# A change to a kernel

A Trainium2 kernel in Tile. Each change is traced through the code before it is run; then its result is given, and at the end why.

## The inputs

From the reference program:

~~~python
D_MODEL = 2048
BATCH = 1
SEQ = 512
DEPTH = 1
HEAD_DIM = 128
A_Q_HEADS = 8
A_KV_HEADS = 2
A_GROUP = A_Q_HEADS // A_KV_HEADS
WINDOW = 128
A_BLOCK = 128
B_HEADS = 8
GRID_W = 64
WIN_H = 8
WIN_W = 16
Q_COL_BLOCK = 16
K_COL_SPAN = Q_COL_BLOCK + WIN_W
D_FF = 5632
CONV_W = 3
ROPE_THETA = 10000.0
EPS = 1e-6
NEG = -1e30
A_Q_DIM = A_Q_HEADS * HEAD_DIM
A_KV_DIM = A_KV_HEADS * HEAD_DIM
B_DIM = B_HEADS * HEAD_DIM
IN_SPLITS = [A_Q_DIM, A_KV_DIM, A_KV_DIM, B_DIM, B_DIM, B_DIM, D_MODEL, D_MODEL]
IN_COLS = sum(IN_SPLITS)
kernel_name = "hybrid_window_gqa_natten_convglu"
_drawn_inputs = setup_inputs
def setup_inputs(seed: int = 0) -> dict:
    key = jax.random.key(seed)
    ks = jax.random.split(key, 20)
    f32 = jnp.float32
    def nrm(k, shape, scale):
        return jax.random.normal(k, shape, f32) * scale
    L = DEPTH
    return {
        "x": jax.random.normal(ks[0], (BATCH, SEQ, D_MODEL), f32),
        "norm_mix": 1.0 + nrm(ks[1], (L, D_MODEL), 0.02),
        "w_in": nrm(ks[2], (L, D_MODEL, IN_COLS), D_MODEL ** -0.5),
        "a_q_norm": 1.0 + nrm(ks[3], (L, HEAD_DIM), 0.02),
        "a_k_norm": 1.0 + nrm(ks[4], (L, HEAD_DIM), 0.02),
        "a_sink": nrm(ks[5], (L, A_Q_HEADS), 0.5),
        "b_q_norm": 1.0 + nrm(ks[6], (L, HEAD_DIM), 0.02),
        "b_k_norm": 1.0 + nrm(ks[7], (L, HEAD_DIM), 0.02),
        "b_rpb": nrm(ks[8], (L, B_HEADS, 2 * WIN_H - 1, 2 * WIN_W - 1), 0.1),
        "w_branch_a": nrm(ks[9], (L, A_Q_DIM, D_MODEL), A_Q_DIM ** -0.5),
        "w_branch_b": nrm(ks[10], (L, B_DIM, D_MODEL), B_DIM ** -0.5),
        "w_out": nrm(ks[11], (L, D_MODEL, D_MODEL), D_MODEL ** -0.5),
        "norm_ffn": 1.0 + nrm(ks[12], (L, D_MODEL), 0.02),
        "w_up": nrm(ks[13], (L, D_MODEL, 2 * D_FF), D_MODEL ** -0.5),
        "conv_w": nrm(ks[14], (L, CONV_W, 2 * D_FF), CONV_W ** -0.5),
        "conv_b": nrm(ks[15], (L, 2 * D_FF), 0.01),
        "w_down": nrm(ks[16], (L, D_FF, D_MODEL), D_FF ** -0.5),
    }
def setup_inputs(seed=0):
    import zlib
    import numpy as np
    out = dict(_drawn_inputs(seed))
    spreads = {}
    factors = {'norm_mix': 8.0,
     'a_q_norm': 8.0,
     'a_k_norm': 8.0,
     'a_sink': 8.0,
     'b_q_norm': 8.0,
     'b_k_norm': 8.0,
     'b_rpb': 6.726,
     'norm_ffn': 3.904,
     'conv_b': 7.769}
    for name, (base, spread) in spreads.items():
        noise = np.random.default_rng([zlib.crc32(name.encode()), seed]).standard_normal(out[name].shape)
        drawn = base * np.exp(spread * noise) if base else spread * noise
        out[name] = __import__('jax').numpy.asarray(drawn.astype(out[name].dtype))
    for name, factor in factors.items():
        out[name] = (out[name] * factor).astype(out[name].dtype)
    return out
~~~

## The kernel

This version passes the check below. Parts that the changes do not touch are left out, as marked.

~~~python
import math
from collections import deque
from contextlib import ExitStack
from functools import partial
import concourse.bass as bass
import concourse.tile as tile
from concourse import mybir
from concourse.masks import make_identity
from concourse._compat import with_exitstack
F32 = mybir.dt.float32
F32R = mybir.dt.float32r
AF = mybir.ActivationFunctionType
ALU = mybir.AluOpType
AX = mybir.AxisListType
PSUM = bass.MemoryType.PSUM
P = 128
D = 2048
S = 512
NT = S // P
KD = D // P
D_FF = 5632
HD = 128
EPS = 1e-6
ISQ = 1.0 / math.sqrt(HD)
KEPT = (("gffn", 16), ("conv_w", 264), ("conv_b", 88))
SMALLS = (("gqb", 1), ("gkb", 1), ("sink", 8), ("gqa", 128), ("gka", 128),
          ("cos", 256), ("sin", 256), ("mask_a", 384), ("mask_b", 112))
N_SLOTS, N_P, N_TR, AHEAD = 56, 8, 4, 400
ATTENTION_RATE, RATE = 1.25, 3
UP_EARLY = (0, 1)
READY = (2, 4, 6, 9, 12, 15, 16, 16)
C_QA, C_KVA, C_QB, C_KB, C_VB, C_GA, C_GB = 0, 1024, 1536, 2560, 3584, 4608, 6656
@with_exitstack
def trunk_kernel(
    ctx: ExitStack,
    tc: tile.TileContext,
    x_t, w_in, w_branch_a, w_branch_b, w_out, w_up, w_down,
    norm_mix, small_in, bias_b,
    out,
):
    nc = tc.nc
    pool = lambda name, bufs, **kw: ctx.enter_context(tc.tile_pool(name=name, bufs=bufs, **kw))
    const = pool("const", 1)
    big = pool("big", 1)
    tmp = pool("tmp", 1)
    small = pool("small", 4)
    pool("edge", 1, side="right").tile([P, 8], F32, tag="edge", name="edge")
    wst_ctx, att_ctx = ExitStack(), ExitStack()
    wst = wst_ctx.enter_context(
        tc.tile_pool(name="wst", bufs=3, side="right", reuse_waits="tile"))
    attp = lambda name, bufs, **kw: att_ctx.enter_context(tc.tile_pool(name=name, bufs=bufs, **kw))
    att = attp("att", 1)
    banks = {
        "mm": attp("pmm", 4, space=PSUM),
        "tr": attp("ptr", N_TR, space=PSUM),
    }
    def slot(dt=F32):
        return big.tile([P, S], dt, tag="s", name="s", bufs=N_SLOTS)
    def scratch():
        return tmp.tile([P, S], F32, tag="t", name="t", bufs=4)
    def bank(tag):
        return banks[tag].tile([P, S], F32, tag=tag, name=tag)
    def dma(dst, src):
        tc.keep_in_program_order(nc.sync.dma_start(dst, src))
    def mm(o, l, r, start, stop):
        nc.tensor.matmul(o, l, r, start=start, stop=stop, skip_group_check=True)
    gmix = const.tile([P, KD], F32, tag="gmix", name="gmix")
    dma(gmix, norm_mix)
    warm = const.tile([P, 1], F32, tag="warm", name="warm")
    nc.vector.memset(warm, 0.0)
    nc.scalar.activation(warm, warm, AF.Square)
    ident = const.tile([P, P], F32, tag="ident", name="ident")
    make_identity(nc, ident)
    mhalf = const.tile([P, 16], F32, tag="mhalf", name="mhalf")
    nc.gpsimd.memset(mhalf, -0.5)
    ones = const.tile([P, P], F32, tag="ones", name="ones")
    nc.gpsimd.memset(ones, 1.0)
    nsink = const.tile([P, 8], F32, tag="nsink", name="nsink")
    n_kept = sum(width for _, width in KEPT)
    smalls = const.tile([P, n_kept], F32, tag="smalls", name="smalls")
    masks = att.tile([P, small_in.shape[1] - n_kept], F32, tag="masks", name="masks")
    part = {}
    for held, names in ((smalls, KEPT), (masks, SMALLS)):
        at = 0
        for name, width in names:
            part[name] = held[:, at:at + width]
            at += width
    gffn, gqb, gkb, mb = part["gffn"], part["gqb"], part["gkb"], part["mask_b"]
    gqa, gka, sink_s, ma, cb = part["gqa"], part["gka"], part["sink"], part["mask_a"], part["conv_b"]
    cw = part["conv_w"].rearrange("p (f w) -> p f w", w=3)
    cos_s = part["cos"].rearrange("p (t f) -> p t f", t=NT)
    sin_s = part["sin"].rearrange("p (t f) -> p t f", t=NT)
    def load_smalls():
        dma(smalls, small_in[:, :n_kept])
        dma(masks, small_in[:, n_kept:])
        nc.vector.tensor_scalar(nsink, sink_s, -1.0, None, op0=ALU.mult)
    steps, units, queue = [], [], deque()
    at = {"load": 0, "sums": 0, "prep": 0, "use": 0, "early": 0}
    def step(layout, w, cols, acts, evac, k0=0, nk=KD, before=None, pre=None, post=None, rate=RATE):
        width = sum(n for _, n in cols)
        kpb = 1024 // width
        steps.append(partial(
            run_step, layout, kpb, width, nk, acts, evac, before, pre, post, rate))
        for k in range(0, nk, kpb):
            units.append(Plain(w, k0 + k, kpb, cols))
    class Plain:
        def __init__(self, w, k, kpb, cols):
            self.w, self.k, self.kpb, self.cols = w, k, kpb, cols
        def load(self, pieces=1):
            kpb = self.kpb
            self.raw = wst.tile([P, 1024], F32, tag="raw", name="raw", bufs=3)
            view, c0 = self.raw.rearrange("p (a n) -> p a n", a=kpb), 0
            for c, n in self.cols:
                for a in range(0, kpb, kpb // pieces):
                    b = a + kpb // pieces
                    dma(
                        view[:, a:b, c0:c0 + n],
                        self.w[(self.k + a) * P:(self.k + b) * P, c:c + n].rearrange(
                            "(a p) n -> p a n", p=P))
                c0 += n
        def prep(self, pieces=1):
            self.load(pieces)
            hi = wst.tile([P, 1024], F32R, tag="hi", name="hi", bufs=2)
            lo = wst.tile([P, 1024], F32R, tag="lo", name="lo", bufs=2)
            n = 1024 // pieces
            for c in range(0, 1024, n):
                nc.scalar.copy(hi[:, c:c + n], self.raw[:, c:c + n])
                nc.vector.tensor_tensor(
                    lo[:, c:c + n], self.raw[:, c:c + n], hi[:, c:c + n].bitcast(F32),
                    ALU.subtract)
            self.hi = hi.rearrange("p (a n) -> p a n", a=self.kpb)
            self.lo = lo.rearrange("p (a n) -> p a n", a=self.kpb)
    def prep_to(n, **kw):
        for u in units[at["prep"]:n + 1]:
            if isinstance(u, Product) and "w" not in ffn:
                return
            u.prep(**kw)
            at["prep"] += 1
    def advance():
        prep_to(at["use"] + 1)
        while at["sums"] < len(twins) and twins[at["sums"]].first <= at["use"] + 2:
            if "f" not in ffn:
                return
            twins[at["sums"]].sums()
            at["sums"] += 1
        while at["load"] < len(twins) and twins[at["load"]].first <= at["use"] + 4:
            if at["early"] < len(early):
                break
            twins[at["load"]].load()
            at["load"] += 1
        make_early()
    def next_unit():
        u = units[at["use"]]
        at["use"] += 1
        return u
    def run_queued(n):
        with tc.high_priority(offset=AHEAD):
            for _ in range(min(n, len(queue))):
                queue.popleft()()
    def run_step(layout, kpb, width, nk, acts, evac, before, pre, post, rate):
        if pre:
            pre()
        outs = width // P if layout == "f" else NT
        ps = [bank("mm") for _ in range(outs)]
        for kb in range(nk // kpb):
            if before:
                before(kb)
            u = next_unit()
            hi, lo = u.hi, u.lo
            advance()
            run_queued(int((kb + 1) * rate) - int(kb * rate))
            for o in range(outs):
                for a in range(kpb):
# ... lines 174 to 181 left out
                    mm(dst, lh, rh, k == 0, False)
                    mm(dst, lh, rl, False, False)
                    mm(dst, ll, rh, False, k == nk - 1)
        for o in range(outs):
            evac(o, ps[o])
        if post:
            post()
    last = {}
    def split(src, alloc=slot, g=None):
        hi, lo = alloc(F32R), alloc(F32R)
        if g is None:
            nc.scalar.copy(hi, src)
            nc.vector.tensor_tensor(lo, src, hi.bitcast(F32), ALU.subtract)
        else:
            last["act"] = nc.scalar.activation(hi, src, AF.Copy, scale=g).ins
            last["dve"] = nc.vector.scalar_tensor_tensor(
                lo, src, g, hi.bitcast(F32), op0=ALU.mult, op1=ALU.subtract).ins
        return hi, lo
    def rs_from(ss, n, count):
        nc.vector.tensor_scalar(ss, ss, 1.0 / count, EPS, op0=ALU.mult, op1=ALU.add)
        nc.gpsimd.tensor_tensor(ss, ss, mhalf[:, :n], ALU.pow)
    def square_sum(name, k, src):
        if k == 0:
            sq = sums[name] = tmp.tile([P, S], F32, tag="sq", name="sq", bufs=1)
            nc.scalar.activation(sq, src, AF.Square)
        else:
            one = scratch()
            nc.scalar.activation(one, src, AF.Square)
            nc.vector.tensor_tensor(sums[name], sums[name], one, ALU.add)
    def row_factor(name):
        sq, b = sums[name], bank("tr" if "tr" in banks else "mm")
        for t in range(NT):
            nc.tensor.matmul(b[:, t:t + 1], sq[:, t * P:(t + 1) * P], ones[:, :1],
                             start=True, stop=True)
        rs = const.tile([P, NT], F32, tag="rs" + name, name="rs")
        nc.vector.tensor_scalar(rs, b[:, :NT], 1.0 / D, EPS, op0=ALU.mult, op1=ALU.add)
        nc.gpsimd.tensor_tensor(rs, rs, mhalf[:, :NT], ALU.pow)
        for t in range(NT):
            dg = scratch()[:, :P]
            nc.vector.tensor_scalar(dg, ident, rs[:, t:t + 1], None, op0=ALU.mult)
            nc.tensor.matmul(b[:, t * P:(t + 1) * P], ones, dg, start=True, stop=True)
        row = const.tile([P, S], F32, tag="row", name="row")
        nc.scalar.copy(row, b)
        return rs, row
    hT, h2T, rows, sums = [], [], {}, {}
    xt, squared = [], []
    def load_xT(n):
        for k in range(len(xt), len(xt) + n):
            xt.append(slot())
            dma(xt[k], x_t[k * P:(k + 1) * P])
    def first_loads():
        load_xT(1)
        hT.append(split(xt[0], g=gmix[:, :1]))
        prep_to(0, pieces=2)
        load_xT(1)
        prep_to(1)
        load_xT(4)
    def split_hT(kb):
        done = len(hT)
        for k in range(done, READY[kb]):
            hT.append(split(xt[k], g=gmix[:, k:k + 1]))
        load_xT(min(READY[min(kb + 3, 7)] , KD) - len(xt))
        if kb == 5:
            load_smalls()
        with tc.issue_after(last["act"]), tc.issue_after(last["dve"]):
            for k in range(len(squared), done):
                squared.append(square_sum("m", k, xt[k]))
        if kb == 7:
            rows["rs"], rows["m"] = row_factor("m")
    def head_square(ps, nh, t, sums):
        raw = att.tile([P, 4, HD], F32, tag="qr", name="qr", bufs=5)
        nc.scalar.activation(raw[:, :nh], ps[:, :nh * HD].rearrange("p (h d) -> p h d", d=HD),
                             AF.Copy, scale=rows["rs"][:, t:t + 1])
        sq = scratch().rearrange("p (h d) -> p h d", d=HD)
        nc.scalar.activation(sq[:, :nh], raw[:, :nh], AF.Square)
        rs = sums[:, t, :nh]
        nc.vector.tensor_reduce(rs, sq[:, :nh], AX.X, ALU.add)
        rs_from(rs, nh, HD)
        return raw
    def head_norm(raw, nh, t, sums):
        nc.vector.tensor_tensor(
            raw[:, :nh], raw[:, :nh],
            sums[:, t, :nh].unsqueeze(2).to_broadcast([P, nh, HD]), ALU.mult)
    def rotary(raw, nh, g, t):
        nc.vector.tensor_tensor(
            raw[:, :nh], raw[:, :nh], g.unsqueeze(1).to_broadcast([P, nh, HD]), ALU.mult)
        r4 = raw.rearrange("p h (two f) -> p h two f", two=2)[:, :nh]
        a = scratch().rearrange("p (h two f) -> p h two f", two=2, f=HD // 2)[:, :nh]
        b = scratch().rearrange("p (h two f) -> p h two f", two=2, f=HD // 2)[:, :nh]
        cs = cos_s[:, t].unsqueeze(1).unsqueeze(1).to_broadcast([P, nh, 2, HD // 2])
        sn = sin_s[:, t].unsqueeze(1).unsqueeze(1).to_broadcast([P, nh, 2, HD // 2])
        nc.vector.tensor_tensor(a, r4, cs, ALU.mult)
        nc.vector.tensor_tensor(b, r4, sn, ALU.mult)
        nc.vector.tensor_tensor(r4[:, :, 0], a[:, :, 0], b[:, :, 1], ALU.subtract)
        nc.vector.tensor_tensor(r4[:, :, 1], a[:, :, 1], b[:, :, 0], ALU.add)
    def heads_T(tiles, h, g=None, grid=False):
        b = bank("tr")
        bv = b.rearrange("p (j r c) -> p r j c", j=4, r=8)
        for t in range(NT):
            o = bv[:, 2 * t:2 * t + 2] if grid else b[:, t * P:(t + 1) * P]
            nc.tensor.transpose(o, tiles[t][:, h], ident)
        return split(b, g=g)
    def row_heads(cols, nh, rotate, finish, on_evac=None, then=(), **kw):
        tiles, sums, res = [None] * NT, small.tile([P, NT, 4], F32, tag="rq", name="rq", bufs=3), [None] * nh
        def evac(t, ps):
            if on_evac:
                on_evac(t, ps)
            tiles[t] = head_square(ps, nh, t, sums)
        def rows_of(t):
            head_norm(tiles[t], nh, t, sums)
            if rotate is not None:
                rotary(tiles[t], nh, rotate, t)
        def head(h):
            res[h] = finish(tiles, h)
        def post():
            queue.extend(partial(rows_of, t) for t in range(NT))
            queue.extend(partial(head, h) for h in range(nh))
            queue.extend(then)
        step("t", w_in, cols, hT, evac, post=post, rate=ATTENTION_RATE, **kw)
        return res
    def split_rows(vh, vl, ps, rs):
        nc.scalar.activation(vh, ps, AF.Copy, scale=rs)
        nc.vector.scalar_tensor_tensor(
            vl, ps, rs, vh.bitcast(F32), op0=ALU.mult, op1=ALU.subtract)
    def v_b(pair):
        raws, res = [], [None] * 2
        def evac(m, ps):
            v = att.tile([P, S], F32, tag="v", name="v", bufs=4)
            nc.scalar.copy(
                v.rearrange("p (j r c) -> p j r c", j=4, r=8),
                ps.rearrange("p (r j c) -> p j r c", j=4, r=8))
            raws.append(v)
        def head(h):
            v = raws[h].rearrange("p (j r c) -> p j r c", j=4, r=8)
            nc.vector.tensor_tensor(
                v, v, rows["m"].rearrange("p (r j c) -> p j r c", j=4, r=8), ALU.mult)
            b = bank("tr")
            for j in range(4):
                nc.tensor.transpose(
                    b[:, j * P:(j + 1) * P], raws[h][:, j * P:(j + 1) * P], ident)
            res[h] = split(b)
        step("f", w_in, [(C_VB + pair * 256, 256)], hT, evac,
             post=lambda: queue.extend(partial(head, h) for h in range(2)),
             rate=ATTENTION_RATE)
        return res
    def kq_b(pair, v):
        def finish(tiles, h):
            return heads_T(tiles, h, gqb if h < 2 else gkb, grid=True)
        def run(i):
            behind(attention_b(pair * 2 + i, res[i], res[2 + i], v[i]))
        res = row_heads(
            [(C_QB + pair * 256, 256), (C_KB + pair * 256, 256)], 4, None, finish,
            then=[partial(run, 0), partial(run, 1)] + [behind] * (pair == 3))
    def kv_a(**kw):
        vh, vl = [], []
        def evac_v(t, ps):
            if t % 2 == 0:
                vh.append(slot(F32R))
                vl.append(slot(F32R))
            half = slice((t % 2) * 256, (t % 2) * 256 + 256)
            split_rows(vh[-1][:, half], vl[-1][:, half], ps[:, 256:], rows["rs"][:, t:t + 1])
        k = row_heads([(C_KVA, 512)], 2, gka, heads_T, on_evac=evac_v, **kw)
        return k, (vh, vl)
    def q_a(half, k, v):
        def run(i):
            behind(attention_a(half * 4 + i, res[i], k, v))
        res = row_heads([(C_QA + half * 512, 512)], 4, gqa, heads_T,
                        then=[partial(run, i) for i in range(4)])
    pending = []
    def behind(finish=None):
        if pending:
            pending.pop()()
        if finish:
            pending.append(finish)
    def attention(dst, q, k, v_at, add_bias, sink_h=None, grid=False):
        nm = small.tile([P, 4], F32, tag="nm", name="nm")
        sm = small.tile([P, 4], F32, tag="sm", name="sm")
        pr, spans = [], []
        for j in range(4):
# ... lines 361 to 368 left out
            s = att.tile([P, 384], F32, tag="p", name="p", bufs=N_P)
# ... lines 370 to 379 left out
        if sink_h is not None:
            es = small.tile([P, 4], F32, tag="es", name="es")
            nc.scalar.activation(es, nm, AF.Exp, bias=sink_s[:, sink_h:sink_h + 1])
            nc.vector.tensor_tensor(sm, sm, es, ALU.add)
        rc = small.tile([P, 4], F32, tag="rc", name="rc")
# ... lines 385 to 389 left out
    def attention_out(dst, pr, spans, v_at, grid):
        acc = bank("tr")
        for kt in range(4):
# ... lines 393 to 399 left out
            ph = att.tile([P, 384], F32R, tag="ph", name="ph", bufs=2)
            pl = att.tile([P, 384], F32R, tag="pl", name="pl", bufs=2)
# ... lines 402 to 408 left out
        res = att.tile([P, S], F32, tag="o", name="o", bufs=2)
# ... lines 410 to 416 left out
    def attention_b(h, q, k, v):
        bias = att.tile([P, 384], F32, tag="bias", name="bias", bufs=2)
        dma(bias, bias_b[:, h * 384:(h + 1) * 384])
        def add_bias(j, k0, n, ps, s):
            off = (k0 - j + 1) * P
            m0, nt = ((0, 2), (32, 3), (32, 3), (80, 2))[j]
            nc.vector.scalar_tensor_tensor(
                s, ps, ISQ, bias[:, off:off + n], op0=ALU.mult, op1=ALU.add)
            s4 = s.rearrange("p (i r c) -> p i r c", i=nt, c=16)
            msk = mb[:, m0:m0 + nt * 16].rearrange("p (i c) -> p i c", c=16)
            nc.vector.tensor_tensor(
                s4, s4, msk.unsqueeze(2).to_broadcast([P, nt, 8, 16]), ALU.add)
        return attention(
            out_b[h], q, k,
            lambda kt: (v[0][:, kt * P:(kt + 1) * P], v[1][:, kt * P:(kt + 1) * P]),
            add_bias, grid=True)
    def attention_a(h, q, k, v):
        g = h // 4
        def add_bias(j, k0, n, ps, s):
            off = (k0 - j + 1) * P
            nc.vector.scalar_tensor_tensor(
                s, ps, ISQ, ma[:, off:off + n], op0=ALU.mult, op1=ALU.add)
        def v_at(kt):
            c = (kt % 2) * 256 + g * P
            return v[0][kt // 2][:, c:c + P], v[1][kt // 2][:, c:c + P]
        return attention(out_a[h], q, k[g], v_at, add_bias, sink_h=h)
    dram = pool("dram", 1, space=bass.MemoryType.DRAM)
    out_a = [dram.tile([P, S], F32, name=f"out_a{h}") for h in range(8)]
    out_b = [dram.tile([P, S], F32, name=f"out_b{h}") for h in range(8)]
    ka, va = kv_a(before=split_hT, pre=first_loads)
    q_a(0, ka, va)
    v = v_b(0)
    q_a(1, ka, va)
    for pair in range(4):
        kq_b(pair, v)
        if pair < 3:
            v = v_b(pair + 1)
    ffn, twins, early, made = {}, [], [], deque()
    class Twin:
        def __init__(self, w, d, c, first, kept):
            self.w, self.first = w[d][:, :, :, :, c:c + 256], first
            self.kept = kept and dram.tile([P, 4, 512], F32, name=f"sums{first}")
        def fetch(self, *planes):
            self.f = ffn["f"].tile([P, 7, 512], F32, tag="f", name="f", bufs=2)
            for f, a, h in ((0, 0, 0), (1, 1, 0), (3, 0, 1), (6, 1, 1)):
                if f in planes:
                    dma(self.f[:, f].rearrange("p (b n) -> p b n", b=2), self.w[:, :, a, h])
        def load(self):
            if self.kept:
                self.fetch(0, 1, 6)
                dma(self.f[:, 2:6], self.kept)
            else:
                self.fetch(0, 1, 3, 6)
        def add(self):
            f = self.f
            nc.vector.tensor_tensor(
                f[:, 2:4], f[:, 0:7:6], f[:, 3].unsqueeze(1).to_broadcast([P, 2, 512]), ALU.add)
            nc.vector.tensor_tensor(f[:, 4], f[:, 2], f[:, 6], ALU.add)
            nc.vector.tensor_tensor(f[:, 5], f[:, 4], f[:, 1], ALU.add)
        def sums(self):
            if not self.kept:
                self.add()
        def fetch_all(self):
            self.fetch(0, 1, 3, 6)
        def keep(self):
            nc.gpsimd.dma_start(self.kept, self.f[:, 2:6])
    def make_early():
        at["tick"] = at.get("tick", 0) + 1
        if "f" not in ffn or at["early"] == len(early) and not made:
            return
        if made and made[0][1] == 1:
            made.popleft()[0].keep()
        elif made and made[0][1] == 0 and (len(made) == 2 or at["early"] == len(early)):
            made[0][0].add()
            made[0][1] = 1
            return
        while len(made) < 2 and at["early"] < len(early):
            t = early[at["early"]]
            t.fetch_all()
            made.append([t, 0])
            at["early"] += 1
    class Product:
        def __init__(self, twin, i):
            self.twin, self.s = twin, slice(i * 256, i * 256 + 256)
        def prep(self):
            self.parts = []
            for tag, a, b in (("a", 0, 4), ("b", 4, 7)):
                hi = ffn["w"].tile([P, b - a, 256], F32R, tag="h" + tag, name="wh", bufs=2)
                lo = ffn["w"].tile([P, b - a, 256], F32R, tag="l" + tag, name="wl", bufs=2)
                f = self.twin.f[:, a:b, self.s]
                nc.scalar.copy(hi, f)
                nc.vector.tensor_tensor(lo, f, hi.bitcast(F32), ALU.subtract)
                self.parts += [(hi[:, i], lo[:, i]) for i in range(b - a)]
    def quad(tag):
        return ffn["q"].tile([P, 2, S], F32, tag=tag, name=tag, bufs=2)
    def forms(src):
        y = src.rearrange("p j (t n) -> p (j t) n", t=2)
        t = quad("o").rearrange("p j (t n) -> p (j t) n", t=2)
        nc.vector.tensor_tensor(t[:, 0], y[:, 3], y[:, 1], ALU.subtract)
        nc.vector.tensor_tensor(t[:, 1], y[:, 0], y[:, 1], ALU.subtract)
        nc.vector.tensor_tensor(t[:, 2], t[:, 0], y[:, 0], ALU.add)
        nc.vector.tensor_tensor(t[:, 3], t[:, 2], y[:, 2], ALU.subtract)
        res = []
        for v in (y[:, 0], y[:, 2], t[:, 0], t[:, 1], t[:, 2], y[:, 3], t[:, 3]):
            o = slot(F32R)
            nc.scalar.copy(o[:, :256], v)
            nc.vector.tensor_tensor(o[:, 256:], v, o[:, :256].bitcast(F32), ALU.subtract)
            res.append(o)
        return res
    def products(w, c, pairs, acts, evac, before=None, kept=False):
        def run():
            ps = []
            for i, j in enumerate(pairs):
                if before:
                    before(i)
                u = next_unit()
                for f, (wh, wl) in enumerate(u.parts):
                    if i == 0:
                        ps.append(bank("mm"))
                    a = acts[j][f]
                    for m in range(2):
                        o, s = ps[f][:, m * 256:(m + 1) * 256], slice(m * P, (m + 1) * P)
                        mm(o, wh[:, s], a[:, :256], i == m == 0, False)
                        mm(o, wh[:, s], a[:, 256:], False, False)
                        mm(o, wl[:, s], a[:, :256], False, i == len(pairs) - 1 and m == 1)
                if i == len(pairs) - 1:
                    combine(ps, evac)
                advance()
                run_queued(1)
            if before:
                before(len(pairs))
        steps.append(run)
        v = w.rearrange("(d b a p) (h n) -> d p b a h n", b=2, a=2, p=P, h=2)
        for j in pairs[::2]:
            t = Twin(v, j // 2, c, len(units), kept)
            twins.append(t)
            units.extend(Product(t, i) for i in range(2))
            if kept:
                early.append(t)
    def combine(ps, evac):
        q1, q2, q7, q5, q6, q3, q4 = [p.rearrange("p (m n) -> p m n", m=2) for p in ps]
        v = lambda: scratch().rearrange("p (m n) -> p m n", m=2)
        top, low, p1, u3 = quad("u"), quad("u"), v(), v()
        left, right = slice(0, 256), slice(256, 512)
        nc.scalar.copy(p1, q1)
        nc.vector.tensor_tensor(top[:, :, left], q2, p1, ALU.add)
        nc.vector.tensor_tensor(p1, p1, q6, ALU.subtract)
        nc.vector.scalar_tensor_tensor(u3, q7, -1.0, p1, op0=ALU.mult, op1=ALU.subtract)
        nc.vector.tensor_tensor(low[:, :, right], u3, q5, ALU.subtract)
        nc.vector.tensor_tensor(p1, p1, q5, ALU.add)
        nc.vector.tensor_tensor(top[:, :, right], q3, p1, ALU.add)
        nc.vector.tensor_tensor(low[:, :, left], u3, q4, ALU.subtract)
        evac(top, low)
    def end_attention():
        run_queued(len(queue))
        behind()
        att_ctx.close()
        ffn["f"], ffn["q"] = pool("f", 2), pool("q", 2)
        banks.clear()
        banks["mm"] = pool("pmm2", 8, space=PSUM)
    ra, sg, merged, oa, ob = {}, {}, [None] * KD, [], []
    def gates(c0, base, evac, **kw):
        step("f", w_in, [(c0 + base * P, 512)], hT, lambda m, ps: evac(base + m, ps), **kw)
    def branch(w, m0, acts, evac, **kw):
        step("f", w, [(m0 * P, 512)], acts, lambda m, ps: evac(m0 + m, ps), nk=8, **kw)
    def sigmoid(m, ps, s):
        nc.vector.tensor_tensor(s, ps, rows["m"], ALU.mult)
        nc.scalar.activation(s, s, AF.Sigmoid)
    half = {}
    def slot_of(tag):
        if tag is None:
            return slot()
        if tag not in half:
            half[tag] = quad(tag)
            return half[tag][:, 0]
        return half.pop(tag)[:, 1]
    def gate_first(store):
        def evac(m, ps):
            tag = {2: "u", 3: "o"}.get(m // 4) if store is sg else None
            store[m] = slot_of(tag)
            sigmoid(m, ps, store[m])
        return evac
    def gate_after(m, ps):
        s = scratch()
        sigmoid(m, ps, s)
        nc.vector.tensor_tensor(ra[m], ra[m], s, ALU.mult)
    def evac_a(m, ps):
        if m < 8:
            nc.vector.tensor_tensor(ra[m], ps, ra[m], ALU.mult)
        else:
            ra[m] = slot_of("a" if m < 12 else None)
            nc.scalar.copy(ra[m], ps)
    def evac_b(m, ps):
        s, r = sg[m], ra[m]
        nc.vector.tensor_tensor(s, ps, s, ALU.mult)
        nc.vector.tensor_tensor(r, r, s, ALU.add)
        merged[m] = split(r)
    def split_out(dst, src):
        for o in src:
            t = scratch()
            dma(t, o)
            dst.append(split(t))
    for blk in range(2):
        gates(C_GA, blk * 4, gate_first(ra))
    def before_a():
        end_attention()
        split_out(oa, out_a)
# ... lines 624 to 627 left out
    def before_b(kb):
        if kb >= 4:
            split_out(ob, out_b[2 * kb - 8:2 * kb - 6])
# ... lines 631 to 634 left out
    x2, h2, scaled = [None] * KD, {}, {}
    total = [[dram.tile([P, 2, S], F32, name=f"total{h}{s}") for s in range(4)] for h in range(2)]
    def scale_pair(j):
        scaled[j] = quad("a")
        for i in range(2):
            m = 2 * j + i
            nc.scalar.activation(scaled[j][:, i], x2[m], AF.Copy, scale=gffn[:, m:m + 1])
    def form_pair(j):
        if j not in scaled:
            scale_pair(j)
        h2[j] = forms(scaled.pop(j))
    def project_out(n):
        def pre():
            for m in range(4 * n, 4 * n + 4):
                x2[m] = slot()
                dma(x2[m], x_t[m * P:(m + 1) * P])
        def before(kb):
            if n == 1 and kb in (2, 5):
                form_pair(0 if kb == 2 else 1)
            if n == 2 and kb == 3:
                scale_pair(2)
                scale_pair(3)
            if n == 3 and kb in (2, 4, 6, 7):
                form_pair({2: 2, 4: 3, 6: 4, 7: 5}[kb])
        def evac(o, ps):
            m = 4 * n + o
            nc.vector.tensor_tensor(x2[m], ps, x2[m], ALU.add)
            nc.gpsimd.dma_start(total[m // 8][m % 8 // 2][:, m % 2], x2[m])
            square_sum("f", m, x2[m])
        def post():
            if n == 3:
                wst_ctx.close()
                ffn["w"] = ctx.enter_context(
                    tc.tile_pool(name="w", bufs=2, side="right", reuse_waits="tile"))
                prep_to(at["use"] + 1)
                form_pair(6)
                form_pair(7)
        step("f", w_out, [(n * 512, 512)], merged, evac, pre=pre, before=before, post=post)
    for n in range(4):
        project_out(n)
    pairs_ff = D_FF // 256
    act = [dram.tile([P, 2, S], F32, name=f"act{j}") for j in range(pairs_ff)]
    def conv(u, idx):
        o, before, after = quad("o"), quad("a"), quad("a")
        nc.vector.tensor_tensor(
            u, u, rows["f"].unsqueeze(1).to_broadcast([P, 2, S]), ALU.mult)
        for m in range(2):
            i = idx + m
            nc.scalar.activation(
                o[:, m], u[:, m], AF.Identity, bias=cb[:, i:i + 1], scale=cw[:, i, 1:2])
            nc.scalar.activation(before[:, m], u[:, m], AF.Copy, scale=cw[:, i, 0:1])
            nc.scalar.activation(after[:, m], u[:, m], AF.Copy, scale=cw[:, i, 2:3])
        nc.gpsimd.dma_start(o[:, :, 1:], before[:, :, :S - 1], accum_op=ALU.add)
        nc.gpsimd.dma_start(o[:, :, :S - 1], after[:, :, 1:], accum_op=ALU.add)
        return o
    def up(s):
        def evac(gate, val):
            held = {}
            def gate_part():
                held["g"] = conv(gate, 2 * s)
            def val_part():
                held["v"] = conv(val, 44 + 2 * s)
            def out_part():
                g, v = held["g"], held["v"]
                nc.scalar.activation(g, g, AF.Silu)
                nc.vector.tensor_tensor(v, g, v, ALU.mult)
                nc.gpsimd.dma_start(act[s], v)
            queue.extend((gate_part, lambda: None, lambda: None, val_part,
                          lambda: None, lambda: None, out_part))
        def before(i):
            if s == 0 and i == 5:
                rows["f"] = row_factor("f")[1]
            if s == pairs_ff - 1 and i >= 1:
                form_down(0, i - 1)
        products(w_up, s * 256, range(8), h2, evac, before=before, kept=s in UP_EARLY)
    def down(part, pairs, nxt=()):
        last = not nxt
        skip = len(pairs) - len(nxt)
        for s in range(4):
            old = []
            def evac(top, low, s=s, old=old):
                for h, t in enumerate((top, low)):
                    if not last:
                        nc.gpsimd.dma_start(total[h][s], t, accum_op=ALU.add)
                    else:
                        nc.vector.tensor_tensor(t, t, old[h], ALU.add)
                        m = 8 * h + 2 * s
                        nc.scalar.dma_start(
                            out[m * P:(m + 2) * P].rearrange("(m p) n -> p m n", p=P), t)
            def before(i, s=s, old=old):
                if last and i == len(pairs) - 2:
                    for h in range(2):
                        old.append(quad("a"))
                        dma(old[h], total[h][s])
                if s == 3:
                    for n in FORM[part][i]:
                        form_down(part + 1, n)
            products(w_down, s * 256, pairs, down_forms[part], evac, before=before, kept=True)
    down_forms = {0: {}, 1: {}, 2: {}}
    def form_down(part, j):
        a = quad("a")
        dma(a, act[j])
        down_forms[part][j] = forms(a)
    FORM = {0: [()] + [(8 + i,) for i in range(8)],
            1: [()] + [(16 + i,) for i in range(6)] + [(), ()],
            2: [()] * 9}
    for s in range(pairs_ff):
        up(s)
    down(0, range(0, 8), range(8, 16))
# ... lines 744 to 747 left out
def kernel(**inputs):
# ... lines 749 to 762 left out
    def col_mask(j, t0, t1):
        qc = 16 * j + np.arange(P)[:, None] % 16
        kc = 16 * t0 + np.arange(16 * (t1 - t0))[None, :]
        cs = np.clip(qc - 8, 0, 48)
        return np.where((kc >= cs) & (kc < cs + 16), 0.0, -1e30)
# ... lines 768 to 795 left out
    args = [nc.dram_tensor(n, v.shape, mybir.dt.from_np(v.dtype), kind="ExternalInput").ap()
            for n, v in arrays.items()]
    args.append(nc.dram_tensor("out_x", (D, S), F32, kind="ExternalOutput").ap())
# ... lines 799 to 803 left out
~~~

## The check

Each version is built for the chip and then run in the instruction-level simulator with its race detector on. The run must end, and the outputs must be finite and agree with the reference within bounds. A version can fail by a data race, a semaphore race, a deadlock, NaN or inf, wrong values, a read of memory that it has not written, or a refusal by the build. The simulator fills memory that was never written with NaN and refuses most reads of bytes that still belong to an earlier tile. Tile gives a tile its slot at its first write; tiles of one tag take their slots in the order in which the code first writes them, while other ready work may be reordered; a deadlock over slots is found when the kernel is built.

## Change 1, to the kernel above

~~~diff
--- before.py
+++ after.py
@@ -27,7 +27,6 @@
           ("cos", 256), ("sin", 256), ("mask_a", 384), ("mask_b", 112))
 N_SLOTS, N_P, N_TR, AHEAD = 56, 8, 4, 400
 ATTENTION_RATE, RATE = 1.25, 3
-UP_EARLY = (0, 1)
 READY = (2, 4, 6, 9, 12, 15, 16, 16)
 C_QA, C_KVA, C_QB, C_KB, C_VB, C_GA, C_GB = 0, 1024, 1536, 2560, 3584, 4608, 6656
 @with_exitstack
@@ -42,14 +41,13 @@
     pool = lambda name, bufs, **kw: ctx.enter_context(tc.tile_pool(name=name, bufs=bufs, **kw))
     const = pool("const", 1)
     big = pool("big", 1)
-    tmp = pool("tmp", 1)
     small = pool("small", 4)
     pool("edge", 1, side="right").tile([P, 8], F32, tag="edge", name="edge")
-    wst_ctx, att_ctx = ExitStack(), ExitStack()
-    wst = wst_ctx.enter_context(
-        tc.tile_pool(name="wst", bufs=3, side="right", reuse_waits="tile"))
+    wst_ctx, att_ctx, f_ctx = ExitStack(), ExitStack(), ExitStack()
+    wst = wst_ctx.enter_context(tc.tile_pool(name="wst", bufs=3, reuse_waits="tile"))
     attp = lambda name, bufs, **kw: att_ctx.enter_context(tc.tile_pool(name=name, bufs=bufs, **kw))
-    att = attp("att", 1)
+    att = attp("att", 1, side="right")
+    tmp = {"p": attp("tmp", 1, side="right"), "n": 4}
     banks = {
         "mm": attp("pmm", 4, space=PSUM),
         "tr": attp("ptr", N_TR, space=PSUM),
@@ -57,7 +55,7 @@
     def slot(dt=F32):
         return big.tile([P, S], dt, tag="s", name="s", bufs=N_SLOTS)
     def scratch():
-        return tmp.tile([P, S], F32, tag="t", name="t", bufs=4)
+        return tmp["p"].tile([P, S], F32, tag="t", name="t", bufs=tmp["n"])
     def bank(tag):
         return banks[tag].tile([P, S], F32, tag=tag, name=tag)
     def dma(dst, src):
@@ -95,7 +93,7 @@
         dma(masks, small_in[:, n_kept:])
         nc.vector.tensor_scalar(nsink, sink_s, -1.0, None, op0=ALU.mult)
     steps, units, queue = [], [], deque()
-    at = {"load": 0, "sums": 0, "prep": 0, "use": 0, "early": 0}
+    at = {"load": 0, "sums": 0, "prep": 0, "use": 0}
     def step(layout, w, cols, acts, evac, k0=0, nk=KD, before=None, pre=None, post=None, rate=RATE):
         width = sum(n for _, n in cols)
         kpb = 1024 // width
@@ -138,16 +136,10 @@
             at["prep"] += 1
     def advance():
         prep_to(at["use"] + 1)
-        while at["sums"] < len(twins) and twins[at["sums"]].first <= at["use"] + 2:
-            if "f" not in ffn:
-                return
-            twins[at["sums"]].sums()
-            at["sums"] += 1
-        while at["load"] < len(twins) and twins[at["load"]].first <= at["use"] + 4:
-            if at["early"] < len(early):
-                break
-            twins[at["load"]].load()
-            at["load"] += 1
+        for phase, d in (("sums", 2), ("load", 6)):
+            while at[phase] < len(batches) and batches[at[phase]].ready(phase, at["use"] + d):
+                getattr(batches[at[phase]], phase)()
+                at[phase] += 1
         make_early()
     def next_unit():
         u = units[at["use"]]
@@ -202,7 +194,7 @@
         nc.gpsimd.tensor_tensor(ss, ss, mhalf[:, :n], ALU.pow)
     def square_sum(name, k, src):
         if k == 0:
-            sq = sums[name] = tmp.tile([P, S], F32, tag="sq", name="sq", bufs=1)
+            sq = sums[name] = tmp["p"].tile([P, S], F32, tag="sq", name="sq", bufs=1)
             nc.scalar.activation(sq, src, AF.Square)
         else:
             one = scratch()
@@ -451,79 +443,92 @@
         kq_b(pair, v)
         if pair < 3:
             v = v_b(pair + 1)
-    ffn, twins, early, made = {}, [], [], deque()
+    ffn, batches, early, made = {}, [], [], []
+    keep = tc.keep_in_program_order
     class Twin:
         def __init__(self, w, d, c, first, kept):
             self.w, self.first = w[d][:, :, :, :, c:c + 256], first
             self.kept = kept and dram.tile([P, 4, 512], F32, name=f"sums{first}")
-        def fetch(self, *planes):
-            self.f = ffn["f"].tile([P, 7, 512], F32, tag="f", name="f", bufs=2)
-            for f, a, h in ((0, 0, 0), (1, 1, 0), (3, 0, 1), (6, 1, 1)):
-                if f in planes:
-                    dma(self.f[:, f].rearrange("p (b n) -> p b n", b=2), self.w[:, :, a, h])
+        def ready(self, phase, n):
+            return "f" in ffn and not early and self.first <= n
         def load(self):
-            if self.kept:
-                self.fetch(0, 1, 6)
-                dma(self.f[:, 2:6], self.kept)
+            self.x = ffn["f"].tile([P, 4, 512], F32, tag="x", name="x", bufs=3)
+            for f, (a, h) in enumerate(((0, 0), (1, 0), (1, 1), (0, 1))):
+                dma(self.x[:, f].rearrange("p (b n) -> p b n", b=2), self.w[:, :, a, h])
+        def sums(self):
+            self.s = ffn["f"].tile([P, 3, 512], F32, tag="s", name="sm", bufs=1)
+            x, s = self.x, self.s
+            keep(nc.vector.tensor_tensor(s[:, 1], x[:, 0], x[:, 3], ALU.add))
+            keep(nc.vector.tensor_tensor(x[:, 3], x[:, 3], x[:, 2], ALU.add))
+            keep(nc.vector.tensor_tensor(s[:, 0], s[:, 1], x[:, 2], ALU.add))
+            keep(nc.vector.tensor_tensor(s[:, 2], s[:, 0], x[:, 1], ALU.add))
+        def store(self):
+            nc.gpsimd.dma_start(self.kept[:, 0], self.x[:, 3])
+            nc.gpsimd.dma_start(self.kept[:, 1:], self.s)
+        def part(self, b, i):
+            return (self.s if b else self.x)[:, :, i * 256:i * 256 + 256]
+    class Single:
+        def __init__(self, twin, i):
+            self.twin, self.i, self.first = twin, i, twin.first + i
+        def ready(self, phase, n):
+            return "single" in ffn and self.first <= n
+        def load(self):
+            f = self.f = ffn["f"].tile([P, 7, 256], F32, tag="f", name="f", bufs=4)
+            w = self.twin.w[:, self.i]
+            dma(f[:, 0:2], w[:, :, 0])
+            dma(f[:, 2], w[:, 1, 1])
+            if self.twin.kept is False:
+                dma(f[:, 3], w[:, 0, 1])
             else:
-                self.fetch(0, 1, 3, 6)
-        def add(self):
-            f = self.f
-            nc.vector.tensor_tensor(
-                f[:, 2:4], f[:, 0:7:6], f[:, 3].unsqueeze(1).to_broadcast([P, 2, 512]), ALU.add)
-            nc.vector.tensor_tensor(f[:, 4], f[:, 2], f[:, 6], ALU.add)
-            nc.vector.tensor_tensor(f[:, 5], f[:, 4], f[:, 1], ALU.add)
+                dma(f[:, 3:], self.twin.kept[:, :, self.i * 256:self.i * 256 + 256])
         def sums(self):
-            if not self.kept:
-                self.add()
-        def fetch_all(self):
-            self.fetch(0, 1, 3, 6)
-        def keep(self):
-            nc.gpsimd.dma_start(self.kept, self.f[:, 2:6])
+            if self.twin.kept is False:
+                f = self.f
+                keep(nc.vector.tensor_tensor(f[:, 5], f[:, 0], f[:, 3], ALU.add))
+                keep(nc.vector.tensor_tensor(f[:, 3], f[:, 3], f[:, 2], ALU.add))
+                keep(nc.vector.tensor_tensor(f[:, 4], f[:, 5], f[:, 2], ALU.add))
+                keep(nc.vector.tensor_tensor(f[:, 6], f[:, 4], f[:, 1], ALU.add))
+        def part(self, b, i):
+            return self.f[:, 4:] if b else self.f[:, :4]
     def make_early():
-        at["tick"] = at.get("tick", 0) + 1
-        if "f" not in ffn or at["early"] == len(early) and not made:
+        if "f" not in ffn or not early:
             return
-        if made and made[0][1] == 1:
-            made.popleft()[0].keep()
-        elif made and made[0][1] == 0 and (len(made) == 2 or at["early"] == len(early)):
-            made[0][0].add()
-            made[0][1] = 1
-            return
-        while len(made) < 2 and at["early"] < len(early):
-            t = early[at["early"]]
-            t.fetch_all()
-            made.append([t, 0])
-            at["early"] += 1
+        move = ("load", "sums", "store")[len(made)]
+        getattr(early[0], move)()
+        made.append(move)
+        if move == "store":
+            made.clear()
+            early.pop(0)
     class Product:
-        def __init__(self, twin, i):
-            self.twin, self.s = twin, slice(i * 256, i * 256 + 256)
+        def __init__(self, batch, i):
+            self.batch, self.i = batch, i
         def prep(self):
             self.parts = []
-            for tag, a, b in (("a", 0, 4), ("b", 4, 7)):
-                hi = ffn["w"].tile([P, b - a, 256], F32R, tag="h" + tag, name="wh", bufs=2)
-                lo = ffn["w"].tile([P, b - a, 256], F32R, tag="l" + tag, name="wl", bufs=2)
-                f = self.twin.f[:, a:b, self.s]
-                nc.scalar.copy(hi, f)
-                nc.vector.tensor_tensor(lo, f, hi.bitcast(F32), ALU.subtract)
-                self.parts += [(hi[:, i], lo[:, i]) for i in range(b - a)]
+            for b, (tag, n) in enumerate((("a", 4), ("b", 3))):
+                hi = ffn["w"].tile([P, n, 256], F32R, tag="h" + tag, name="wh", bufs=2)
+                lo = ffn["w"].tile([P, n, 256], F32R, tag="l" + tag, name="wl", bufs=2)
+                f = self.batch.part(b, self.i)
+                keep(nc.scalar.copy(hi, f))
+                keep(nc.vector.tensor_tensor(lo, f, hi.bitcast(F32), ALU.subtract))
+                self.parts += [(hi[:, i], lo[:, i]) for i in range(n)]
     def quad(tag):
         return ffn["q"].tile([P, 2, S], F32, tag=tag, name=tag, bufs=2)
     def forms(src):
         y = src.rearrange("p j (t n) -> p (j t) n", t=2)
-        t = quad("o").rearrange("p j (t n) -> p (j t) n", t=2)
-        nc.vector.tensor_tensor(t[:, 0], y[:, 3], y[:, 1], ALU.subtract)
-        nc.vector.tensor_tensor(t[:, 1], y[:, 0], y[:, 1], ALU.subtract)
-        nc.vector.tensor_tensor(t[:, 2], t[:, 0], y[:, 0], ALU.add)
-        nc.vector.tensor_tensor(t[:, 3], t[:, 2], y[:, 2], ALU.subtract)
+        one, two = (scratch().rearrange("p (t n) -> p t n", t=2) for _ in range(2))
+        t = one[:, 0], one[:, 1], two[:, 0], two[:, 1]
+        nc.vector.tensor_tensor(
+            one, y[:, 3::-3], y[:, 1].unsqueeze(1).to_broadcast([P, 2, 256]), ALU.subtract)
+        nc.vector.tensor_tensor(t[2], t[0], y[:, 0], ALU.add)
+        nc.vector.tensor_tensor(t[3], t[2], y[:, 2], ALU.subtract)
         res = []
-        for v in (y[:, 0], y[:, 2], t[:, 0], t[:, 1], t[:, 2], y[:, 3], t[:, 3]):
+        for v in (y[:, 0], y[:, 2], t[3], t[1], t[2], t[0], y[:, 3]):
             o = slot(F32R)
             nc.scalar.copy(o[:, :256], v)
             nc.vector.tensor_tensor(o[:, 256:], v, o[:, :256].bitcast(F32), ALU.subtract)
             res.append(o)
         return res
-    def products(w, c, pairs, acts, evac, before=None, kept=False):
+    def products(w, c, pairs, acts, evac, before=None, single=False, kept=()):
         def run():
             ps = []
             for i, j in enumerate(pairs):
@@ -548,30 +553,33 @@
         steps.append(run)
         v = w.rearrange("(d b a p) (h n) -> d p b a h n", b=2, a=2, p=P, h=2)
         for j in pairs[::2]:
-            t = Twin(v, j // 2, c, len(units), kept)
-            twins.append(t)
-            units.extend(Product(t, i) for i in range(2))
-            if kept:
+            t = Twin(v, j // 2, c, len(units), j // 2 in kept)
+            held = [Single(t, 0), Single(t, 1)] if single else [t, t]
+            batches.extend(held if single else held[:1])
+            units.extend(Product(b, i) for i, b in enumerate(held))
+            if j // 2 in kept:
                 early.append(t)
     def combine(ps, evac):
-        q1, q2, q7, q5, q6, q3, q4 = [p.rearrange("p (m n) -> p m n", m=2) for p in ps]
+        q1, q2, q4, q5, q6, q7, q3 = [p.rearrange("p (m n) -> p m n", m=2) for p in ps]
         v = lambda: scratch().rearrange("p (m n) -> p m n", m=2)
-        top, low, p1, u3 = quad("u"), quad("u"), v(), v()
+        top, low, p1, v2 = quad("u"), quad("u"), v(), v()
         left, right = slice(0, 256), slice(256, 512)
-        nc.scalar.copy(p1, q1)
-        nc.vector.tensor_tensor(top[:, :, left], q2, p1, ALU.add)
-        nc.vector.tensor_tensor(p1, p1, q6, ALU.subtract)
-        nc.vector.scalar_tensor_tensor(u3, q7, -1.0, p1, op0=ALU.mult, op1=ALU.subtract)
-        nc.vector.tensor_tensor(low[:, :, right], u3, q5, ALU.subtract)
-        nc.vector.tensor_tensor(p1, p1, q5, ALU.add)
-        nc.vector.tensor_tensor(top[:, :, right], q3, p1, ALU.add)
-        nc.vector.tensor_tensor(low[:, :, left], u3, q4, ALU.subtract)
+        keep(nc.scalar.copy(p1, q1))
+        keep(nc.vector.tensor_tensor(top[:, :, left], q2, p1, ALU.add))
+        keep(nc.vector.tensor_tensor(v2, p1, q6, ALU.subtract))
+        keep(nc.vector.tensor_tensor(p1, v2, q5, ALU.add))
+        keep(nc.vector.scalar_tensor_tensor(v2, q7, -1.0, v2, op0=ALU.mult, op1=ALU.subtract))
+        keep(nc.vector.tensor_tensor(low[:, :, right], v2, q5, ALU.subtract))
+        keep(nc.vector.tensor_tensor(low[:, :, left], v2, q4, ALU.subtract))
+        keep(nc.vector.tensor_tensor(top[:, :, right], q3, p1, ALU.add))
         evac(top, low)
     def end_attention():
         run_queued(len(queue))
         behind()
         att_ctx.close()
-        ffn["f"], ffn["q"] = pool("f", 2), pool("q", 2)
+        ffn["q"] = pool("q", 2, side="right")
+        tmp["p"], tmp["n"] = pool("tmp2", 1, side="right"), 3
+        ffn["f"] = f_ctx.enter_context(tc.tile_pool(name="f", bufs=3, side="right"))
         banks.clear()
         banks["mm"] = pool("pmm2", 8, space=PSUM)
     ra, sg, merged, oa, ob = {}, {}, [None] * KD, [], []
@@ -664,8 +672,7 @@
         def post():
             if n == 3:
                 wst_ctx.close()
-                ffn["w"] = ctx.enter_context(
-                    tc.tile_pool(name="w", bufs=2, side="right", reuse_waits="tile"))
+                ffn["w"] = ctx.enter_context(tc.tile_pool(name="w", bufs=2, reuse_waits="tile"))
                 prep_to(at["use"] + 1)
                 form_pair(6)
                 form_pair(7)
@@ -674,39 +681,45 @@
         project_out(n)
     pairs_ff = D_FF // 256
     act = [dram.tile([P, 2, S], F32, name=f"act{j}") for j in range(pairs_ff)]
+    def scale(u):
+        keep(nc.vector.tensor_tensor(
+            u, u, rows["f"].unsqueeze(1).to_broadcast([P, 2, S]), ALU.mult))
     def conv(u, idx):
         o, before, after = quad("o"), quad("a"), quad("a")
-        nc.vector.tensor_tensor(
-            u, u, rows["f"].unsqueeze(1).to_broadcast([P, 2, S]), ALU.mult)
         for m in range(2):
             i = idx + m
-            nc.scalar.activation(
-                o[:, m], u[:, m], AF.Identity, bias=cb[:, i:i + 1], scale=cw[:, i, 1:2])
-            nc.scalar.activation(before[:, m], u[:, m], AF.Copy, scale=cw[:, i, 0:1])
-            nc.scalar.activation(after[:, m], u[:, m], AF.Copy, scale=cw[:, i, 2:3])
+            keep(nc.scalar.activation(
+                o[:, m], u[:, m], AF.Identity, bias=cb[:, i:i + 1], scale=cw[:, i, 1:2]))
+            keep(nc.scalar.activation(before[:, m], u[:, m], AF.Copy, scale=cw[:, i, 0:1]))
+            keep(nc.scalar.activation(after[:, m], u[:, m], AF.Copy, scale=cw[:, i, 2:3]))
         nc.gpsimd.dma_start(o[:, :, 1:], before[:, :, :S - 1], accum_op=ALU.add)
         nc.gpsimd.dma_start(o[:, :, :S - 1], after[:, :, 1:], accum_op=ALU.add)
         return o
     def up(s):
         def evac(gate, val):
             held = {}
-            def gate_part():
-                held["g"] = conv(gate, 2 * s)
-            def val_part():
-                held["v"] = conv(val, 44 + 2 * s)
             def out_part():
                 g, v = held["g"], held["v"]
-                nc.scalar.activation(g, g, AF.Silu)
-                nc.vector.tensor_tensor(v, g, v, ALU.mult)
+                keep(nc.scalar.activation(g, g, AF.Silu))
+                keep(nc.vector.tensor_tensor(v, g, v, ALU.mult))
                 nc.gpsimd.dma_start(act[s], v)
-            queue.extend((gate_part, lambda: None, lambda: None, val_part,
-                          lambda: None, lambda: None, out_part))
+            wait = lambda: None
+            queue.extend((
+                partial(scale, gate), lambda: held.update(g=conv(gate, 2 * s)),
+                wait, partial(scale, val), lambda: held.update(v=conv(val, 44 + 2 * s)),
+                wait, wait, out_part))
         def before(i):
             if s == 0 and i == 5:
                 rows["f"] = row_factor("f")[1]
             if s == pairs_ff - 1 and i >= 1:
                 form_down(0, i - 1)
-        products(w_up, s * 256, range(8), h2, evac, before=before, kept=s in UP_EARLY)
+            if s == pairs_ff - 1 and i == 6:
+                f_ctx.close()
+                ffn["f"] = ctx.enter_context(
+                    tc.tile_pool(name="f2", bufs=4, side="right", reuse_waits="tile"))
+                ffn["single"] = True
+                advance()
+        products(w_up, s * 256, range(8), h2, evac, before=before)
     def down(part, pairs, nxt=()):
         last = not nxt
         skip = len(pairs) - len(nxt)
@@ -729,7 +742,8 @@
                 if s == 3:
                     for n in FORM[part][i]:
                         form_down(part + 1, n)
-            products(w_down, s * 256, pairs, down_forms[part], evac, before=before, kept=True)
+            products(w_down, s * 256, pairs, down_forms[part], evac, before=before,
+                     single=True, kept=[d for d in range(11) if d % 3 != 2])
     down_forms = {0: {}, 1: {}, 2: {}}
     def form_down(part, j):
         a = quad("a")
~~~

### Trace

1. The hunks in order.
 - `UP_EARLY` is removed.
 - `wst` moves to the left side. `att` and `tmp` go on the right inside `att_ctx`, and `scratch` takes its pool and count from a dict.
 - The `early` counter goes. `advance` now runs phases `("sums", 2), ("load", 6)` over `batches`.
 - `sq` moves to `tmp["p"]`.
 - `Twin` is rebuilt with tags `x` (3) and `s` (1). `Single` is new, with tag `f` (4).
 - `make_early` does one move per call.
 - `Product.prep` is wrapped in `keep`.
 - `forms` uses two scratch tiles instead of quad "o", with reordered results. `combine` is reordered and kept.
 - `end_attention` opens `q`, `tmp2` with 3 scratch tiles, and `f`.
 - Pool `w` moves left.
 - `conv` is kept and `scale` is split out of it.
 - The last `up` swaps pool `f` for `f2`. `down` uses Singles and keeps d%3 != 2.

2. Does the space hold after `end_attention`? Bytes per partition:
 - big 56×2048 = 114688; wst 7×4096 = 28672; q 3×2×4096 = 24576; tmp2 (3+1)×2048 = 8192; f 3×8192+6144 = 30720. Sum 206848.
 - const, with 32-byte rounding: 64+32+512+64+512+32+1472+32+32+2048 = 4800.
 - small 192+4×128 = 704; edge 32.
 - Total 212384, against about 212800. It fits by about 400 bytes for the printed tags; omitted lines could hold others.
 - Later `w` is 2×(4096+4096+3072+3072) = 28672, equal to wst, and `f2` is 4×7168 = 28672, under 30720. Pool `f` is the last opened on the right, so closing it is stack-ordered.

3. Is the algebra preserved? Twin planes are x0=A11, x1=A12, x2=A22, x3=A21. Sums give s1=A11+A21, x3=A21+A22, s0=s1+A22, s2=s0+A12.
 - In `forms`, `y[:, 3::-3]` is y3, y0, so `one` is (y3−y1, y0−y1); t2=t0+y0, t3=t2−y2.
 - Paired results: A11·y0, A12·y2, A22·t3, (A21+A22)·t1, s0·t2, s1·t0, s2·y3. These are q1,q2,q4,q5,q6,q7,q3, as `combine` names them, and the same pairs as before.
 - `combine`: v2=q1−q6; p1=v2+q5; v2=−q7−v2; low right v2−q5; low left v2−q4; top right q3+p1. Equal to the old sums, and each instruction has one PSUM input. Whether the builder takes a negative slice step is not shown.

4. Does `Single` agree with what is stored? `kept[:, 0]` is the updated x3 and `kept[:, 1:]` is s0..s2, loaded into f planes 3..6. The computed route writes f5=s1, f3, f4=s0, f6=s2. The layouts agree.

5. Does the early work finish? Kept d values are 0,1,3,4,6,7,9,10, so 8 per s and 32 twins, needing 96 calls. The printed widths give at most 48+16+16+32 = 112 units after `end_attention`. The exact point is in omitted lines. The old scheme needed about 101 calls to fetch its 52 twins, so 96 is the lighter demand.

6. Twin rotation in `up`. Twin F loads at use=F−6, sums at F−2, and is last read by the prep of F+1 at use=F. In that `advance`, `prep_to` comes first, then the sums of F+2 into the single `s`, then the load of F+6 into the third-back `x`. Three x tiles and one s tile suffice in program order.

7. The switch in the last `up`. Let its units be L..L+7. `before(6)` runs at use=L+6, when units through L+7 have been prepped, so closing `f` loses no prep. The extra `advance()` runs sums first: `first <= L+8` admits Single L+8 before its load. Would `self.f` be missing? Its d is 0, which is kept, so `if self.twin.kept is False` skips the body. No fault there.

8. Do four `f` tiles carry a lead of 6? That `advance` then loads `first <= L+12`: L+8, L+9, L+10, L+11, L+12. That is five tiles for `bufs=4`. L+12 has to take the slot of L+8, freed only by the prep of L+8. That prep comes in the next `advance`, after unit L+6. Nothing it needs sits behind L+12's load: no sync load lies between, and its hi/lo slots are freed by L+6's matmuls. So this first shortage only stalls.

9. The next trip. The `advance` after unit L+6 has use=L+7: it preps L+8, then loads L+13. The tiles L+9..L+12 are unprepped, so L+13 takes the slot of L+9. The prep of L+9 is issued only by the `advance` after unit L+7. What lies between?
 - `before(7)` runs `form_down(0, 6)`: `a = quad("a"); dma(a, act[j])`, then `forms(a)`. The helper `dma` uses `tc.keep_in_program_order(nc.sync.dma_start(...))`, so this load stands behind L+13's load.
 - `forms` first-writes scratch tiles `one` and `two`, tag `t`, from that `a`.
 - Unit L+7 is i=7, the last of the product, so `if i == len(pairs) - 1: combine(ps, evac)` precedes `advance()`. `combine` first-writes scratch `p1` by `keep(nc.scalar.copy(p1, q1))`.
 - Only then comes prep L+9: `keep(nc.scalar.copy(hi, f))`.

10. Is the cycle closed? Load L+13 waits for prep L+9 to release its `f` slot. Prep L+9's kept ACT copy follows `combine`'s kept ACT copy of p1. p1 has tag `t`, whose tiles are first written in code order, so it follows `one` and `two` of form 6. Those read `a`, whose kept DMA follows load L+13. Every edge is one of kept order, first-write order, data or slot release.

 Could the freedom to reorder break it? The unkept `forms` operations may move, but not ahead of their input. The load of L+13 cannot fall behind the load of `a`. Prep cannot pass `combine` on ScalarE. A fourth scratch slot would not help, since the edge is first-write order.

11. Does it recur? In steady state after `advance` at use=n, prep reaches n+1 and loads reach n+6: always five live against four slots. In part 0, s=3, i=7, `FORM[0][7]` is `(14,)`, giving the same sequence again. For `Twin`, each tile covers two units, so a lead of 6 matched three tiles; for `Single`, one tile covers one unit and it does not.

12. Weighing. Algebra, plane layouts and early work hold; the printed space sum fits narrowly. The negative slice and the margin of about 400 bytes are minor refusal risks. The slot cycle at unit L+13 follows from the printed order with no timing choice, and it would be found when the kernel is built. The forecast is a deadlock.

Verdict before the run: it deadlocks (chance of passing: 12 in 100).

### Result

The version deadlocked.

~~~text
DeadlockException: Deadlock detected!
Tile mm_20640 (needed by I-20641, InstMatmult from kernel.py::64) is waiting for a slot of tag 'mm' (without tag= or offset=, a tile's tag is its name) of pool 'pmm2' (bufs=8); all of that tag's slots are held by mm_19921, mm_19928, mm_19935, mm_19942, mm_19949, mm_19956, mm_19963, mm_20633.
Tile f_20503 (needed by I-20504, InstDMACopy from kernel.py::62) is waiting for a slot of tag 'f' (without tag= or offset=, a tile's tag is its name) of pool 'f2' (bufs=4); all of that tag's slots are held by f_20437, f_20441, f_20445, f_20449.
If the tiles on a line above must be live at the same time, raise bufs= for their tag or give some of them another tag.
  line 813, in kernel: with tile.TileContext(nc, schedule_with_timeline_sim=True) as tc:
~~~

## Trying a fix

Steps 9 and 10 found it: f_20503 is the fifth live Single, on load L+13, against the four of 'f2', f_20437 to f_20449. mm_20640 is the consequence, since the stopped combine keeps seven banks. Singles need a lead of five; a fifth slot would not fit.

~~~diff
--- before.py
+++ after.py
@@ -472,5 +472,5 @@
             self.twin, self.i, self.first = twin, i, twin.first + i
         def ready(self, phase, n):
-            return "single" in ffn and self.first <= n
+            return "single" in ffn and self.first + (phase == "load") <= n
         def load(self):
             f = self.f = ffn["f"].tile([P, 7, 256], F32, tag="f", name="f", bufs=4)
~~~

With use=n, prep reaches n+1 and Singles load through n+5, so four are live; each new load takes the slot of the unit just prepped in the same call. The switch loads exactly L+8 to L+11, and sums at n+2 still follow their loads. Twins keep 6, and space is unchanged. What remains is what the deadlock hid: a race around the stored sums or the accumulating DMAs, or wrong values in the new product order. Chance of passing: 77 in 100.

The patched version passed the check.

The pass confirms that a Single lead of five removes the deadlock for the check; the patched version was not run on a chip. "Singles need a lead of five" is too strong: five is the largest lead that four slots carry by this count, and a smaller one also bounds it. "Sums at n+2 still follow their loads" fails at the switch: there the `sums` call of L+8 comes before its load, and it does nothing because its d of 0 is kept (step 7). The patch cures the fault and gives up one unit of load lead for Singles. The lead in `advance` is another place to mend.

## Why change 1 failed

The rule comes from the slots: tag `f` of `f2` has `bufs=4`, and a slot frees only after its Single's prep. Load lead minus prep lead, measured in tiles, may not exceed `bufs` where that prep stands in kept order behind work that needs a later load on the same queue. Before the change, `first <= at["use"] + 4` with two units per tile let F+4 take F's slot after prep F+1, in the same `advance`.

On a chip. The build stops while the instructions are being ordered, so no program exists and nothing reaches a chip.

The trace in hindsight. Steps 8 to 10 decided it, and their order held: the first shortage, at L+12, only stalls, and the cycle closes at L+13. The trace did not mention the `mm` wait, which follows from the stuck `combine`.

The patched version keeps the slice `3::-3`, the pools and the early scheme, which settles for the check the doubts of steps 2, 3 and 5; steps 2 and 5 leaned on left-out lines for their totals. Step 11's recurrence in `down` was not run on its own.

To carry over. When a change alters the load lead, the prep lead, `bufs` or what one staged tile covers, recount the live tiles, as load lead minus prep lead measured in tiles, against `bufs`. Where that count is larger than `bufs`, check whether the release stands in kept order behind work that needs a later load on the same queue.
